# A change to a kernel

A Trainium2 kernel in Tile. Each change is traced through the code before it is run; then its result is given, and at the end why.

## The inputs

From the reference program:

~~~python
D_MODEL = 1024
BATCH = 1
SEQ = 128
DEPTH = 2
DEC_BATCH = 1
DEC_SEQ = 256
PAST_LEN = 128
GRID_W = 64
N_BRANCH = 4
BRANCH_W = 256
RET_HEADS = 4
RET_DK = 64
RET_DV = 64
S5_GROUPS = 16
S5_GROUP_CH = 16
S5_STATE = 64
GLA_HEADS = 4
GLA_DK = 32
GLA_DV = 64
GLA_RANK = 16
GLA_TAU = 16.0
NA_HEADS = 4
NA_DH = 64
NA_WIN_H = 8
NA_WIN_W = 16
D_FF = 4 * D_MODEL
CHUNK = 64
QBLOCK = 128
ROPE_BASE = 10000.0
EPS = 1e-6
IN_SIZES = (RET_HEADS * RET_DK, RET_HEADS * RET_DK, RET_HEADS * RET_DV, RET_HEADS * RET_DV,
            S5_GROUPS * S5_GROUP_CH,
            GLA_HEADS * GLA_DK, GLA_HEADS * GLA_DK, GLA_HEADS * GLA_DV, GLA_HEADS * GLA_DV, 2 * GLA_RANK,
            NA_HEADS * NA_DH, NA_HEADS * NA_DH, NA_HEADS * NA_DH)
D_IN = sum(IN_SIZES)
kernel_name = 'hybrid_diffusion_gated_branch_step'
_first_inputs = setup_inputs
_narrow_inputs = setup_inputs
~~~

The reference program's inputs, by name, type and shape:

~~~text
x_prompt: float32 [1, 128, 1024]
x_sample: float32 [1, 256, 1024]
c: float32 [1, 1024]
cache_na_k: float32 [1, 2, 128, 4, 64]
cache_na_v: float32 [1, 2, 128, 4, 64]
state_ret: float32 [1, 2, 2, 4, 64, 64]
state_s5: float32 [1, 2, 2, 16, 64, 2]
state_gla: float32 [1, 2, 2, 4, 32, 64]
c_ctx: float32 [1024]
w_ada: float32 [2, 1024, 6144]
b_ada: float32 [2, 6144]
g_norm: float32 [2, 4, 1024]
w_in: float32 [2, 1024, 2848]
ret_log_decay: float32 [2, 2, 4]
ret_gn: float32 [2, 256]
s5_lambda_re: float32 [2, 2, 16, 64]
s5_lambda_im: float32 [2, 2, 16, 64]
s5_log_dt: float32 [2, 2, 16]
s5_b_re: float32 [2, 2, 16, 64, 16]
s5_b_im: float32 [2, 2, 16, 64, 16]
s5_c_re: float32 [2, 2, 16, 16, 64]
s5_c_im: float32 [2, 2, 16, 16, 64]
s5_d: float32 [2, 256]
s5_w_glu: float32 [2, 256, 512]
s5_b_glu: float32 [2, 512]
gla_w_gate: float32 [2, 2, 16, 128]
gla_b_gate: float32 [2, 2, 128]
gla_gn: float32 [2, 256]
na_rpb: float32 [2, 4, 15, 31]
w_branch: float32 [2, 4, 256, 1024]
w_merge: float32 [2, 1024, 4096]
b_merge: float32 [2, 4096]
w_out: float32 [2, 1024, 1024]
w_mlp1: float32 [2, 1024, 4096]
w_mlp2: float32 [2, 4096, 1024]
~~~

## The kernel

This version passes the check below. Parts that the changes do not touch are left out, as marked.

~~~python
import math
from contextlib import ExitStack, contextmanager, nullcontext
from itertools import chain
import numpy as np
import concourse.bacc as bacc
import concourse.bass as bass
from concourse import bass_utils, mybir
from concourse.tile import TileContext
F32 = mybir.dt.float32
F32R = mybir.dt.float32r
I32 = mybir.dt.int32
U8 = mybir.dt.uint8
AF = mybir.ActivationFunctionType
ALU = mybir.AluOpType
ADD, SUB, MUL = ALU.add, ALU.subtract, ALU.mult
D = 1024
NCTX = 128
NLAT = 256
T = NCTX + NLAT
DEPTH = 2
KT = D // 128
EPS = 1e-6
G = 16
NB = T // 8
GRID_W = 64
_OFF = np.cumsum([0, 256, 256, 256, 256, 256, 128, 128, 256, 256, 32, 256, 256, 256])
O_RQ, O_RK, O_RV, O_RG, O_SU, O_GQ, O_GK, O_GV, O_GG, O_GLR, O_NQ, O_NK, O_NV = [int(o) for o in _OFF[:13]]
WARM = (1, 0, 0, 0, 8)
CUT1, CUT2 = 9, 9
PR_BG, PR_SET, PR_NORM = 150, 60, 400
RES_POOL = (2, 3, 4, 5, 6)
OUT_ORDER = ((0,), (2,), (1, 3), (5,), (4, 6), (7,))
OUT_POOL = (2, 5)
NORM_ORDER = "h r01 c0 c1 r2 f0 c2 f1 f2 r3 r4 l c3 r5 r6 r7 c4 f3 c5 f4 c7 f5 c6 f7 f6".split()
NW = 3
NPRE = 3
NRAW = 3
RAW4 = 4
LAG0, LAG1 = 2, 44
NA_RATE = 2
READ_LAG = 1
FOUR = ([((0, 1, 2), (k,)) for k in range(3)] + [((3,), range(3))] + [(range(4), (k,)) for k in range(3, 6)]
        + [((b,), (6, 7)) for b in range(4)])
C_GN, C_BADA, C_BMRG, C_BGLU, C_RGN, C_GGN, C_GB, C_RLC, C_RLB = 0, 32, 80, 112, 116, 118, 120, 122, 126
NCOL = 134
class Kernel:
    def __init__(self, ctx, tc, d):
        self.tc, self.nc, self.d = tc, tc.nc, d
        ent = ctx.enter_context
        self.sb = ent(tc.tile_pool(name="sb", bufs=1))
        self.ps = ent(tc.tile_pool(name="ps", bufs=1, space=bass.MemoryType.PSUM))
        self.n = 0
# ... lines 53 to 55 left out
        self.after = {}
# ... lines 57 to 64 left out
    def tile(self, tag, shape, dt=F32, bufs=1):
        self.n += 1
        return self.sb.tile(list(shape), dt, tag=tag, name=f"{tag}_{self.n}", bufs=bufs)
    def c1(self, shape=(128, T), dt=F32):
        return self.tile("c1", shape, dt, 4)
    def c3(self, shape, dt=F32):
        return self.tile("c3", shape, dt, 3)
    def g1(self, shape=(128, T), dt=F32):
        return self.tile("g1", shape, dt, 2)
    def g3(self, shape, dt=F32):
        return self.tile("g3", shape, dt, 3)
    def r3(self, shape, dt=F32):
        return self.tile("r3", shape, dt, 2)
    def mid(self, shape, dt=F32):
        return self.tile("mid", shape, dt, 3)
    def sm(self, shape, dt=F32):
        return self.tile("sm", shape, dt, 7)
    def few(self, n, dt=F32):
        return self.tile("few", [128, n], dt, 9)
    def row(self, tag, dt=F32, shape=(128, 8, T)):
        return self.tile(tag, shape, dt, 1)
    def psum(self, tag, shape, bufs):
        self.n += 1
        return self.ps.tile(list(shape), F32, tag=tag, name=f"{tag}_{self.n}", bufs=bufs)
    def mmps(self, n=T, p=128):
        return self.psum("mm", [p, n], 3)
    def xps(self, n=512, p=128):
        return self.psum("mx", [p, n], 3)
    def yps(self, n=512, p=128):
        return self.psum("my", [p, n], 2)
    def split(self, hi, lo, src):
        self.nc.scalar.copy(hi, src)
        self.nc.vector.tensor_tensor(lo, src, hi.bitcast(F32), op=SUB)
    def prefetch(self, n):
        nc = self.nc
        while len(self.loaded) < n and (self.stream or self.raws):
            self.load_raw()
            self.high()
            self.low()
    def high(self):
# ... lines 105 to 109 left out
        else:
            wh = self.tile("wh", [128, 1024], F32R, NW)
            wl = self.tile("wl", [128, 1024], F32R, NW)
# ... lines 113 to 116 left out
    def spare_w(self):
        return [self.r3([128, 1024], F32R) for _ in range(2)]
    def low(self):
        wh, wl, raw = self.half
        cols = raw.shape[-1]
        self.nc.vector.tensor_tensor(wl[:, :cols], raw, wh[:, :cols].bitcast(F32), op=SUB)
        self.loaded.append((wh, wl))
        self.load_raw()
    def load_raw(self):
        while self.stream and len(self.raws) < self.nraw:
            ap = self.stream.pop(0)
            raw = self.tile("wf", [128, 1024], bufs=NRAW)[:, :ap.shape[-1]]
            self.nc.sync.dma_start(raw, ap)
            self.raws.append(raw)
    def next_w(self, jobs=True):
        self.prefetch(NPRE)
        if jobs:
            self.step()
        return self.loaded.pop(0)
    def start(self, job, rate=1, later=0):
        self.jobs.append([job, rate, later])
        return job
    def piece(self, j):
        with self.background(j[2]) if j[2] else nullcontext():
            more = next(j[0], self) is not self
        if not more:
            self.jobs.remove(j)
        return more
    def step(self):
        for j in list(self.jobs):
            for _ in range(j[1]):
                if not self.piece(j):
                    break
    def finish(self, *jobs):
        while any(not jobs or j[0] in jobs for j in self.jobs):
            for j in list(self.jobs):
                if not jobs or j[0] in jobs:
                    self.piece(j)
    def mm3(self, out, lh, ll, rh, rl, start, stop):
        mm = self.nc.tensor.matmul
        mm(out, lh, rh, start=start, stop=False)
        mm(out, lh, rl, start=False, stop=False)
        mm(out, ll, rh, start=False, stop=stop)
    def gemm_a(self, out, xs, start=True, stop=True, m=128):
        wh, wl = self.next_w()
        for k, (xh, xl) in enumerate(xs):
            self.mm3(out, wh[:, k * m:(k + 1) * m], wl[:, k * m:(k + 1) * m], xh, xl,
                     start and k == 0, stop and k == len(xs) - 1)
    def gemm_first(self, xs, ordered=True):
        ps = [self.spare[0] if self.spare else self.mmps(), self.mmps(), self.mmps(), self.xps()[:, 0:T]]
# ... lines 167 to 191 left out
    def load(self, tag, name, shape, dt=F32, eng=None):
        t = self.tile(tag, shape, dt)
        (eng or self.nc.gpsimd).dma_start(t, self.d[name])
        return t
    def constants(self):
        nc = self.nc
        self.ident = self.load("ident", "c_ident", [128, 128], eng=nc.sync)
        self.ones = self.tile("ones", [128, 1])
        nc.vector.memset(self.ones, 1.0)
        self.negh = self.tile("negh", [128, 12])
        nc.vector.memset(self.negh, -0.5)
    def constants_late(self):
        nc = self.nc
        self.cent = self.load("cent", "c_cent", [128, 128], eng=nc.sync)
        self.perm = self.load("perm", "c_perm", [128, 128], eng=nc.sync)
        self.bones = self.load("bones", "c_bones", [128, 2], eng=nc.sync)
        gm = self.mid([128, 5, 32])
        nc.sync.dma_start(gm, self.d["c_gmask"])
        self.gmask = self.tile("gmask", [128, 5, 32], U8)
        nc.scalar.copy(self.gmask, gm)
    def exp_acc(self, out, x, n):
# ... lines 213 to 221 left out
        cs = [1.0 / math.factorial(i) for i in range(9)]
        v.tensor_scalar(p, r, cs[8], cs[7], op0=MUL, op1=ADD)
# ... lines 224 to 227 left out
        v.tensor_tensor(out, p, ki.bitcast(F32), op=MUL)
    def cmul(self, eng, ore, oim, are, aim, bre, bim, shape, tmp, conj=False):
        p, q = tmp(shape), tmp(shape)
        eng.tensor_tensor(ore, are, bre, op=MUL)
        eng.tensor_tensor(p, aim, bim, op=MUL)
        eng.tensor_tensor(oim, are, bim, op=MUL)
        eng.tensor_tensor(q, aim, bre, op=MUL)
        eng.tensor_tensor(ore, ore, p, op=ADD if conj else SUB)
        eng.tensor_tensor(oim, oim, q, op=SUB if conj else ADD)
    def s5_setup(self):
# ... lines 238 to 268 left out
        for _ in range(2):
# ... lines 270 to 290 left out
        coef = self.tile("s5coef", [128, 2, n])
# ... lines 292 to 299 left out
        mu = self.tile("s5mu", [128, 2, 2, n])
# ... lines 301 to 304 left out
        pw = self.tile("s5pw", [128, 2, n, 9])
        pv = self.tile("s5pv", [128, 2, n, 8])
# ... lines 307 to 316 left out
    def s5_part(self, l, c):
        a, dr = divmod(c, 2)
        o = dr * 8 + 2 * a
        return slice(o, o + 2), slice(l * 16 + o, l * 16 + o + 2)
# ... lines 321 to 332 left out
        for par in range(2):
# ... lines 334 to 360 left out
    def s5_readout(self, l, bc, bbd):
        nc, d = self.nc, self.d
        dg = self.tile("dg", [128, 2, 16])
# ... lines 364 to 399 left out
    def silu_c(self):
        nc = self.nc
        self.cb = [self.tile("fa", [128, D]), self.tile("fb", [128, 1536])[:, 0:D]]
        for g in range(2):
            cb, th = self.cb[g], self.mid([128, D])
            nc.sync.dma_start(cb, self.d["c2"][g:g + 1, :].to_broadcast([128, D]))
            nc.scalar.activation(th, cb, AF.Tanh, scale=0.5)
            nc.vector.scalar_tensor_tensor(cb, th, 1.0, cb, op0=ADD, op1=MUL)
    def layer_cols(self, l):
        cols = self.tile("cols", [128, NCOL], bufs=2)
        self.nc.sync.dma_start(cols, self.d["cols"][l])
        mod = self.tile("mod", [128, 48, 2], bufs=2)
        return cols, mod
    def ada_col(self, w, mod, n, turn):
        nc = self.nc
        for g in range(2):
            o = mod[:, n, g:g + 1]
            j = self.mid([128, D])
            if (turn + g) % 3 < 2:
                nc.vector.scalar_tensor_tensor(j, w, 0.5, self.cb[g], op0=MUL, op1=MUL, accum_out=o)
            else:
                nc.gpsimd.tensor_tensor(j, w, self.cb[g], op=MUL)
                nc.scalar.activation(j, j, AF.Copy, scale=0.5, accum_out=o)
    def ada(self, l, cm, first, count):
        nc = self.nc
        cols, mod = cm
        for n in range(first, first + count):
            w = self.r3([128, D])
            nc.sync.dma_start(w, self.d["w_ada"][l, n])
            self.ada_col(w, mod, n, 2 * n)
            yield
        fs = slice(first, first + count)
        b = cols[:, C_BADA + first:C_BADA + first + count].unsqueeze(2).to_broadcast([128, count, 2])
        nc.vector.tensor_tensor(mod[:, fs], mod[:, fs], b, op=ADD)
    def ada_load(self, t):
        ws = []
        for n in (2 * t, 2 * t + 1):
            if n < 12 and n % 3 == 0:
                self.w_rows = self.row("r" + "ABCD"[n // 3], shape=(128, 3, 4, 2, 128))
            w = self.w_rows[:, n % 3] if n < 12 else (self.r3 if n < 14 else self.mid)([128, 4, 2, 128])
            self.nc.sync.dma_start(w, self.d["w_ada0"][t, n % 2])
            ws.append(w)
        return ws
    def ada_first(self, rb):
        nc = self.nc
        self.cols, self.mod = cols, mod = self.cm[0]
        fb = self.tile("fb", [128, 1536])
        cs, sel = fb[:, 0:256].rearrange("p (k m) -> p k m", k=8), fb[:, 256:260]
# ... lines 448 to 455 left out
        for _ in range(3):
# ... lines 457 to 475 left out
        scale = self.tile("ma0", [128, 8, 2], bufs=2)
# ... lines 477 to 480 left out
        for t in range(KT):
            with self.first():
# ... lines 483 to 487 left out
                res = self.tile("fa", [128, D])[:, t * 128:(t + 1) * 128]
# ... lines 489 to 498 left out
    def mod_scale(self, tag, part, gn, plus1, half):
        v = self.nc.vector
        o = self.tile(tag, [128, 8, 2], bufs=2)
        gb = self.cols[:, C_GN + 8 * gn:C_GN + 8 * gn + 8].unsqueeze(2).to_broadcast([128, 8, 2])
        with self.first():
            v.scalar_tensor_tensor(o, self.mod[:, 8 * part:8 * part + 8], 1.0 if plus1 else 0.0, gb, op0=ADD, op1=MUL)
            if half:
                v.tensor_scalar(o, o, 0.5, None, op0=MUL)
        return o
    def colsum(self, ps, sq, first, last):
        for i in range(3):
            self.nc.tensor.matmul(ps[:, i * 128:(i + 1) * 128], sq[:, i * 128:(i + 1) * 128],
                                  self.ones.to_broadcast([128, 128]), start=first and i == 0, stop=last and i == 2)
    def sums(self, ps):
        return ps[:, 0:T].rearrange("p (i n) -> p i n", n=128)[:, :, 0]
    def rstd(self, src):
        r = self.few(3)
        self.nc.gpsimd.tensor_tensor(r, src, self.negh[:, 0:3], op=ALU.pow)
        return r
    def spread(self, r, out=None):
        out = self.xps() if out is None else out
        for i in range(3):
            self.nc.tensor.matmul(out[:, i * 128:(i + 1) * 128], r[:, i:i + 1].to_broadcast([128, 128]), self.ident,
                                  start=True, stop=True)
        return out[:, 0:T]
    def first(self):
        return self.tc.high_priority(PR_NORM)
    def no_sync(self, i, before):
        info = mybir.DependencyInfo(mybir.DependencyClass.NoSync, mybir.DependencyReason.DATA)
        self.tc.add_manual_dep(i, before, info, reason="order")
    def traced(self):
        return self.nc.cur_bb.bb.instructions
    @contextmanager
    def in_order(self):
        traced = self.traced()
        n = len(traced)
        yield
        nc = self.nc
        last = {e.engine: None for e in (nc.tensor, nc.vector, nc.scalar, nc.gpsimd)}
        for j, i in enumerate(traced[n:], n):
            if i.engine in last and (i.engine != nc.tensor.engine or j >= self.dry):
                if last[i.engine]:
                    self.no_sync(i, last[i.engine])
                last[i.engine] = i.name
        self.after = last
    @contextmanager
    def background(self, later):
        traced = self.traced()
        n = len(traced)
        self.tc.cur_priority += later
        yield
        self.tc.cur_priority -= later
        for i in traced[n:]:
            if self.after.get(i.engine):
                self.no_sync(i, self.after[i.engine])
    def hold(self):
        e = (self.nc.vector.engine, self.nc.scalar.engine, self.nc.gpsimd.engine)
        self.after = {i.engine: i.name for i in self.traced() if i.engine in e}
# ... lines 557 to 561 left out
        for c, cs in ((0, slice(0, NCTX)), (1, slice(NCTX, T))):
# ... lines 563 to 570 left out
    def run_dry(self, x):
        self.dry = len(self.traced())
        self.spare = (self.mmps(), x) if x is not None else None
    def warm(self, n):
        if self.spare:
            ps, x = self.spare
            for _ in range(n):
                self.nc.tensor.matmul(ps, self.loaded[0][0][:, 0:128], x, start=True, stop=True)
    def norm_first(self, x, tmp):
        nc = self.nc
        ps = self.xps()
# ... lines 582 to 587 left out
        self.ms = self.tile("ms", [128, 3], bufs=2)
# ... lines 589 to 592 left out
    def add_residual(self, ks, e):
        for k in ks:
            e.tensor_tensor(self.m[:, k], self.m[:, k], self.rb1[e is self.nc.vector], op=MUL)
        for k in ks:
            e.tensor_tensor(self.x[:, k], self.x[:, k], self.m[:, k], op=ADD)
    def residual(self, a, more):
# ... lines 599 to 619 left out
        rb = self.spread(r1)
# ... lines 621 to 625 left out
        q, b, v2, ms = self.few(3), self.few(3), self.few(3), self.tile("ms", [128, 3], bufs=2)
# ... lines 627 to 629 left out
        v.tensor_tensor(ms, self.sums(t2), b, op=MUL)
# ... lines 631 to 633 left out
        rb = self.spread(self.rstd(v2))
        self.warm(WARM[4])
        return rb
    def apply_norm(self, rb, scale, shift, order, fast=0, late=()):
        nc = self.nc
        V, P, A = nc.vector, nc.gpsimd, nc.scalar
# ... lines 640 to 642 left out
        def c(k):
            for g, cs in groups:
                V.scalar_tensor_tensor(u[:, k, cs], x[:, k, cs], scale[:, k, g:g + 1], rb[:, cs], op0=MUL, op1=MUL)
            for g, cs in groups:
                if g and k == fast:
                    V.tensor_scalar(hh[:, k, cs], u[:, k, cs], shift[:, k, g:g + 1], None, op0=ADD)
                else:
                    A.activation(hh[:, k, cs], u[:, k, cs], AF.Identity, bias=shift[:, k, g:g + 1])
        def f(k):
            for g, cs in groups:
                V.scalar_tensor_tensor(hl[:, k, cs], u[:, k, cs], shift[:, k, g:g + 1], hh[:, k, cs].bitcast(F32),
                                       op0=ADD, op1=SUB)
        def h():
            self.extra += late
            self.high()
        def r(*ks):
            self.add_residual(ks, P if ks[0] in RES_POOL else V)
# ... lines 660 to 662 left out
    def gate_silu(self, o, hs):
        nc = self.nc
        for i in range(2):
            ps = self.mmps()
            self.gemm_a(ps, hs)
            th = self.c1()
            nc.scalar.activation(th, ps, AF.Tanh, scale=0.5)
            nc.vector.scalar_tensor_tensor(o[:, i], th, 1.0, ps, op0=ADD, op1=MUL)
    def gemm_v(self, o, hs):
        nc = self.nc
        ps = [self.mmps(256) for _ in range(3)]
# ... lines 674 to 684 left out
    def put_branches(self):
        self.brh, self.brl = self.row("rE", F32R), self.row("rX", F32R)
        for br in (1, 3, 0, 2):
            for i in range(2):
                self.split(self.brh[:, 2 * br + i], self.brl[:, 2 * br + i], self.out[br][:, i])
    def head_norm(self, o, gate, gn):
        nc = self.nc
        vps = self.xps()
        for i in range(2):
            ps = self.xps()
            nc.tensor.matmul(ps[:, 0:T], self.cent, o[:, i], start=True, stop=True)
            sq = self.c1()
            nc.scalar.activation(sq, ps[:, 0:T], AF.Square)
            nc.vector.tensor_copy(o[:, i], ps[:, 0:T])
            for j in range(3):
                nc.tensor.matmul(vps[:, i * 6 + 2 * j:i * 6 + 2 * j + 2], sq[:, j * 128:(j + 1) * 128], self.bones,
                                 start=True, stop=True)
        r = self.few(12)
        nc.vector.tensor_scalar(r, vps[:, 0:12], EPS, None, op0=ADD)
        nc.gpsimd.tensor_tensor(r, r, self.negh, op=ALU.pow)
        for i in range(2):
            ps = self.xps()
            for j in range(3):
                for par in range(2):
                    c = i * 6 + 2 * j + par
                    nc.tensor.matmul(ps[64 * par:64 * par + 64, j * 128:(j + 1) * 128], r[:, c:c + 1].to_broadcast([128, 64]),
                                     self.ident, start=True, stop=True)
            nc.vector.tensor_tensor(o[:, i], o[:, i], ps[:, 0:T], op=MUL)
            nc.vector.scalar_tensor_tensor(o[:, i], o[:, i], gn[:, i:i + 1], gate[:, i], op0=MUL, op1=MUL)
    def s5_in(self, l, first):
# ... lines 715 to 723 left out
        self.u8 = self.tile("u8", [128, G, NB])
# ... lines 725 to 731 left out
        vs, xs = vx[:, 0], vx[:, 1]
# ... lines 733 to 753 left out
        vs, xs = self.s5_vx[:, 0], self.s5_vx[:, 1]
        xbd = self.row("rB", shape=(128, 2, 2, 16, NB))
        for par in range(2):
# ... lines 757 to 780 left out
        for par in range(2):
# ... lines 782 to 839 left out
    def gla_in(self, l, hs):
# ... lines 841 to 857 left out
        ps = self.mmps()
        self.gemm_a(ps, hs)
        nc.scalar.mul(self.gq, ps, 32 ** -0.5)
        ps = self.mmps()
        self.gemm_a(ps, hs)
        nc.scalar.copy(self.gk, ps)
        ps = self.mmps(T, 32)
        self.gemm_a(ps, hs, m=32)
# ... lines 866 to 875 left out
        nc.scalar.activation(az, az, AF.Exp, scale=-1.0)
        nc.scalar.activation(az, az, AF.Ln, bias=1.0)
        rs = self.g3([128, 774])
        nc.gpsimd.memset(rs, 1.0)
        nc.gpsimd.memset(rs.rearrange("p (a n) -> p a n", n=129)[:, :, 0:1], 0.0)
        for dr in range(2):
            nc.vector.tensor_tensor(la[:, dr, :, 1:129], la[:, dr, :, 1:129],
                                    az[:, dr].rearrange("p (a b) -> p a b", b=128), op=SUB)
        nc.vector.tensor_tensor_scan(cum, rs, la.rearrange("p a b c -> p (a b c)"), 0.0, MUL, ADD)
    def gla_mix(self, l):
        nc = self.nc
        V, P, A = nc.vector, nc.gpsimd, nc.scalar
        cum, v = self.gcum, self.gv
        q, k = self.gq, self.gk
        qbd = self.qbd
        own = self.ra[:, 0:1536].rearrange("p (i h n) -> p i h n", i=3, h=4)
        far = self.ra[:, 1536:2560].rearrange("p (i h n) -> p i h n", i=2, h=4)
        near = self.gnear
        heads = [slice(32 * h, 32 * h + 32) for h in range(4)]
        def grams(ps, kx, i, w, flip):
            for b in range(128 // w):
                o = i * 128 + w * (b ^ flip)
                nc.tensor.matmul(ps[w * b:w * b + w], kx[:, i * 128 + w * b:i * 128 + w * b + w], qbd[:, :, o:o + w],
                                 start=True, stop=True, tile_position=(0, w * b))
        def decays(lv):
            s = 1 << lv
            nb = 64 // s
            sh = [128, 3, nb, s]
# ... lines 904 to 912 left out
            V.tensor_tensor(e5[:, 1, :, :, 0], em, eb[:, :, :, 0], op=SUB)
            A.activation(ex, ex, AF.Exp, scale=1.0 / 16.0)
            return ex
        for h in range(4):
            A.copy(qbd[heads[h], h], q[heads[h]])
        ex = decays(0)
        ps = self.xps()
        for i in range(3):
            grams(ps[:, i * 128:(i + 1) * 128], k, i, 32, 0)
        A.mul(near, ps[:, 0:T].rearrange("p (a n) -> p a n", n=32), 2.0)
        yield
        for lv in range(7):
            nxt = decays(lv + 1) if lv < 6 else None
            kx = self.g1()
            V.tensor_tensor(kx, k, ex[:, 0], op=MUL)
            for h in range(4):
                V.tensor_tensor(qbd[heads[h], h], q[heads[h]], ex[heads[h], 1], op=MUL)
            ex = nxt
            if lv < 6:
                ps = self.xps()
                for i in range(3):
                    grams(ps[:, i * 128:(i + 1) * 128], kx, i, 32, lv // 5)
                pv = ps[:, 0:T].rearrange("p (a n) -> p a n", n=32)
                if lv < 5:
                    V.copy_predicated(near, self.gmask[:, lv].unsqueeze(1).to_broadcast([128, 12, 32]), pv)
                else:
                    for b in range(4):
                        r, c = slice(32 * b, 32 * b + 32), slice(32 * (b ^ 1), 32 * (b ^ 1) + 32)
                        A.copy(own[r, :, :, c], pv[r].rearrange("p (i h) n -> p i h n", h=4))
            else:
                for i in range(3):
                    ps = self.xps(256)
                    grams(ps, kx, i, 64, 1)
                    for b in range(2):
                        r, c = slice(64 * b, 64 * b + 64), slice(64 - 64 * b, 128 - 64 * b)
                        A.copy(own[r, i, :, c], ps[r].rearrange("p (h n) -> p h n", h=4))
            yield
        for b in range(4):
            r = slice(32 * b, 32 * b + 32)
            A.copy(own[r, :, :, r], near[r].rearrange("p (i h) n -> p i h n", h=4))
        sh = [128, 3, 128]
        fi, eb = cum[:, 0, :, 1:129], cum[:, 1, :, 0:128]
# ... lines 955 to 958 left out
        V.tensor_tensor(qf[:, 1].rearrange("p (i s) -> p i s", i=3), ee, eb, op=SUB)
        A.activation(kf[:, 0], kf[:, 0], AF.Exp, scale=1.0 / 16.0)
        A.activation(kf[:, 1].rearrange("p (i s) -> p i s", i=3), eb, AF.Exp, scale=1.0 / 16.0)
        A.activation(qf[:, 0].rearrange("p (i s) -> p i s", i=3), fi, AF.Exp, scale=1.0 / 16.0)
        A.activation(qf[:, 1], qf[:, 1], AF.Exp, scale=1.0 / 16.0)
        V.tensor_tensor(kf, kf, k.unsqueeze(1).to_broadcast([128, 2, T]), op=MUL)
        V.tensor_tensor(qf, qf, q.unsqueeze(1).to_broadcast([128, 2, T]), op=MUL)
        tot = self.tile("tot", [128, 2])
        A.activation(tot[:, 0:1], cum[:, 0, 1, 128:129], AF.Exp, scale=1.0 / 16.0)
        A.activation(tot[:, 1:2], cum[:, 1, 2, 128:129], AF.Exp, scale=1.0 / 16.0)
        s0 = self.g3([128, 2, 256])
        P.dma_start(s0, self.d["st_gla"][l])
        for kt, qt, dr in ((1, 2, 0), (2, 1, 1)):
            cs = slice(qt * 128, (qt + 1) * 128)
            for h in range(4):
                A.copy(qbd[heads[h], h, cs], qf[heads[h], dr, cs])
            ps = self.xps()
            nc.tensor.matmul(ps, kf[:, dr, kt * 128:(kt + 1) * 128], qbd[:, :, cs], start=True, stop=True)
            A.copy(far[:, kt - 1], ps.rearrange("p (h n) -> p h n", n=128))
        yield
        for dr in range(2):
            ps = self.xps()
            nc.tensor.transpose(ps[:, 0:128], kf[:, dr, 0:128], self.ident)
            kt = self.g1([128, 128])
            A.copy(kt, ps[:, 0:128])
            ps = self.xps()
            nc.tensor.matmul(ps[:, 0:256], kt, v[:, 0], start=True, stop=True)
            so = self.g1([128, 256])
            A.copy(so, ps[:, 0:256])
            P.dma_start(self.d["o_gla"][l, dr], so)
        V.tensor_scalar(qf[:, 0, 256:384], qf[:, 0, 256:384], tot[:, 0:1], None, op0=MUL)
        V.tensor_scalar(qf[:, 1, 128:256], qf[:, 1, 128:256], tot[:, 1:2], None, op0=MUL)
        o = self.g3([128, 2, T])
        tl = [slice(i * 128, (i + 1) * 128) for i in range(3)]
        for pr in range(2):
            ps = self.xps()
            for dr in range(2):
                nc.tensor.matmul(ps[:, 128:384], s0[:, dr, pr * 128:(pr + 1) * 128], qf[:, dr, 128:384],
                                 start=dr == 0, stop=False)
            for par in range(2):
                h = 2 * pr + par
                r = slice(64 * par, 64 * par + 64)
                hv = v[:, :, h * 64:(h + 1) * 64]
                for i in range(3):
                    nc.tensor.matmul(ps[r, tl[i]], hv[:, i], own[:, i, h], start=False, stop=False)
                for i in (1, 2):
                    nc.tensor.matmul(ps[r, tl[3 - i]], hv[:, i], far[:, i - 1, h], start=False, stop=i == 2)
            A.copy(o[:, pr], ps[:, 0:T])
        yield
        self.head_norm(o, self.gg, self.ggn_h)
        yield
        self.out[2] = o
    def ret_in(self, hs):
        nc = self.nc
        ft = self.row("rD", shape=(128, 3072))
        f = [ft[:, i * 768:(i + 1) * 768] for i in range(4)]
        rope = self.r3([128, 2, NLAT])
        nc.sync.dma_start(rope, self.d["c_rope"])
        self.rq, self.rk = (a.rearrange("p (a n) -> p a n", a=2) for a in f[0:2])
        self.rv = f[2].rearrange("p (a n) -> p a n", a=3)
        self.rg = f[3].rearrange("p (a n) -> p a n", a=2)
        for dst, sc in ((self.rq, 1.0), (self.rk, 0.125)):
            for pr in range(2):
                ps = self.mmps()
                self.gemm_a(ps, hs)
                raw = dst[:, pr]
                nc.scalar.mul(raw, ps, sc)
                pp = self.xps()
                nc.tensor.matmul(pp[:, 0:NLAT], self.perm, raw[:, NCTX:T], start=True, stop=True)
                m, c = self.c1([128, NLAT]), self.c1([128, NLAT])
                nc.vector.tensor_tensor(m, pp[:, 0:NLAT], rope[:, 1], op=MUL)
                nc.vector.tensor_tensor(c, raw[:, NCTX:T], rope[:, 0], op=MUL)
                nc.vector.tensor_tensor(raw[:, NCTX:T], c, m, op=ADD)
        self.gemm_v(self.rv, hs)
        self.gate_silu(self.rg, hs)
    def ret_mix(self, l):
        nc = self.nc
        V, A = nc.vector, nc.scalar
        v, q, k = self.rv, self.rq, self.rk
        rs = self.tile("rs", [128, 768])
        s0 = rs[:, 0:512].rearrange("p (a d n) -> p a d n", a=2, d=2)
        sout = rs[:, 512:768].rearrange("p (a d n) -> p a d n", a=2, d=2)
        nc.gpsimd.dma_start(s0, self.d["st_ret"][l])
        u = self.ra[:, 2560:2817]
        nc.gpsimd.dma_start(u, self.d["c_up"])
        for pr in range(2):
            lg = [self.cols[:, C_RLC + 2 * dr + pr:C_RLC + 2 * dr + pr + 1] for dr in range(2)]
            tb = self.r3([128, 768])
            qt = tb[:, 0:512].rearrange("p (d n) -> p d n", d=2)
            kt = tb[:, 512:768].rearrange("p (d n) -> p d n", d=2)
            A.activation(qt[:, 0], u[:, 1:257], AF.Exp, scale=lg[0])
            A.activation(qt[:, 1], u[:, 256:0:-1], AF.Exp, scale=lg[1])
            A.activation(kt[:, 0], u[:, 127::-1], AF.Exp, scale=lg[0])
            A.activation(kt[:, 1], u[:, 0:128], AF.Exp, scale=lg[1])
            V.tensor_tensor(qt, qt, q[:, pr, NCTX:T].unsqueeze(1).to_broadcast([128, 2, NLAT]), op=MUL)
            V.tensor_tensor(kt, kt, k[:, pr, 0:NCTX].unsqueeze(1).to_broadcast([128, 2, NCTX]), op=MUL)
            for dr in range(2):
                ps = self.xps(128)
                nc.tensor.transpose(ps, kt[:, dr], self.ident)
                kx = self.c1([128, 128])
                A.copy(kx, ps)
                ps = self.xps(128)
                nc.tensor.matmul(ps, kx, v[:, 0, pr * 128:(pr + 1) * 128], start=True, stop=True)
                for par in range(2):
                    r = slice(64 * par, 64 * par + 64)
                    A.copy(sout[r, pr, dr], ps[r, 64 * par:64 * par + 64])
            yield
            po = self.yps()
            for dr in range(2):
                nc.tensor.matmul(po[:, 128:384], s0[:, pr, dr], qt[:, dr], start=dr == 0, stop=False)
            for par in range(2):
                h = 2 * pr + par
                r = slice(64 * par, 64 * par + 64)
                b = [self.cols[:, C_RLB + 4 * dr + h:C_RLB + 4 * dr + h + 1] for dr in range(2)]
                rd, rn = self.c1(), self.c1()
                V.tensor_scalar(rd, self.delta, 0.0, b[0], op0=ALU.max, op1=MUL)
                V.tensor_scalar(rn, self.delta, 0.0, b[1], op0=ALU.min, op1=MUL)
                V.tensor_tensor(rd, rd, rn, op=SUB)
                A.activation(rd, rd, AF.Exp)
                V.tensor_tensor(rd[:, 128:256], rd[:, 128:256], self.ident, op=ADD)
                pc = self.xps(128)
                nc.tensor.matmul(pc, k[r, pr, 0:NCTX], q[r, pr, 0:NCTX], start=True, stop=True)
                ps = self.xps()
                for n, i in enumerate((2, 1)):
                    nc.tensor.matmul(ps[:, n * 256:(n + 1) * 256], k[r, pr, i * 128:(i + 1) * 128], q[r, pr, NCTX:T],
                                     start=True, stop=True)
                sl = self.r3([128, 640])
                V.tensor_tensor(sl[:, 512:640], pc, rd[:, 128:256], op=MUL)
                for n in range(2):
                    V.tensor_tensor(sl[:, n * 256:(n + 1) * 256], ps[:, n * 256:(n + 1) * 256],
                                    rd[:, n * 128:n * 128 + 256], op=MUL)
                hv = v[:, :, h * 64:(h + 1) * 64]
                nc.tensor.matmul(po[r, 0:128], hv[:, 0], sl[:, 512:640], start=False, stop=False)
                nc.tensor.matmul(po[r, 128:384], hv[:, 2], sl[:, 0:256], start=False, stop=False)
                nc.tensor.matmul(po[r, 128:384], hv[:, 1], sl[:, 256:512], start=False, stop=True)
            A.copy(q[:, pr], po[:, 0:T])
            yield
        nc.gpsimd.dma_start(self.d["o_ret"][l], sout)
        self.head_norm(q, self.rg, self.rgn_h)
        yield
        self.out[0] = q
    def na_in(self, l, hs, first):
        nc = self.nc
        self.ft = self.row("rE", shape=(128, 3072))
        self.nk = self.tile("fa", [128, 2, 512])
        fb = self.tile("fb", [128, 1536])
        self.nq = fb[:, 0:768].rearrange("p (a n) -> p a n", a=2)
        self.nv = fb[:, 768:1536].rearrange("p (a n) -> p a n", a=3)
        nc.gpsimd.dma_start(self.nk[:, :, T:512], self.d["na_k"][l])
        for i in range(2):
            ps = first[i] if i < len(first) else self.mmps()
            if i >= len(first):
                self.gemm_a(ps, hs)
            with self.first():
                nc.scalar.mul(self.nq[:, i], ps, 0.125)
            if i < len(first) and l == 0:
                self.behind = self.traced()[-1].name
        for pr in range(2):
            ps = self.mmps()
            self.gemm_a(ps, hs)
            with self.first():
                nc.scalar.copy(self.nk[:, pr, 0:T], ps)
        self.gemm_v(self.nv, hs)
        nc.gpsimd.dma_start(self.d["o_nk"][l], self.nk[:, :, 0:NCTX])
        nc.gpsimd.dma_start(self.d["o_nv"][l], self.nv[:, 0])
    def na_mix(self, l):
        nc = self.nc
        V, A = nc.vector, nc.scalar
        q, k, v = self.nq, self.nk, self.nv
        cv = self.ft[:, 2694:2950]
        nc.gpsimd.dma_start(cv, self.d["na_v"][l])
        rb = self.row("rB", shape=(128, 3072))
        unit = 0
        for pr in range(2):
            for i in range(3):
                for par in range(2):
                    h = 2 * pr + par
                    r = slice(64 * par, 64 * par + 64)
                    n = 384 if i else 128
                    o = 1024 * (unit % 3)
                    unit += 1
                    s, pT, bias = rb[:, o:o + n], rb[:, o + 384:o + 384 + n], rb[:, o + 768:o + 1024]
                    ps = self.yps()
                    nc.tensor.matmul(ps[:, 0:n], q[r, pr, 128 * i:128 * (i + 1)], k[r, pr, 128:512] if i else k[r, pr, 0:128],
                                     start=True, stop=True)
                    if i:
                        nc.sync.dma_start(bias, self.d["na_bias"][l, pr, :, par, i - 1])
                        V.tensor_tensor(s[:, 0:256], ps[:, 0:256], bias, op=ADD)
                        A.copy(s[:, 256:384], ps[:, 256:384])
                    else:
                        A.copy(s, ps[:, 0:n])
                    mx, sm, rs = self.few(1), self.few(1), self.few(1)
                    V.tensor_reduce(mx, s, axis=mybir.AxisListType.X, op=ALU.max, negate=True)
                    A.activation(s, s, AF.Exp, bias=mx, accum_out=sm)
                    V.reciprocal(rs, sm)
                    V.tensor_scalar(s, s, rs, None, op0=MUL)
                    yield
                    pt = self.yps()
                    for j in range(n // 128):
                        nc.tensor.transpose(pt[:, j * 128:(j + 1) * 128], s[:, j * 128:(j + 1) * 128], self.ident)
                    A.copy(pT, pt[:, 0:n])
                    vs = [v[:, 1], v[:, 2], cv] if i else [v[:, 0]]
                    for j, lv in enumerate(vs):
                        nc.tensor.matmul(pt[r, 384:512], lv[:, h * 64:(h + 1) * 64], pT[:, j * 128:(j + 1) * 128],
                                         start=j == 0, stop=j == len(vs) - 1)
                    A.copy(q[r, pr, 128 * i:128 * (i + 1)], pt[r, 384:512])
                    yield
        self.out[3] = q
    def gates(self, tag, j, hs):
        nc = self.nc
        gt = self.row(tag)
        for e in range(2):
            for n in range(4):
                ps = self.mmps()
                self.gemm_a(ps, hs)
                c = n * 8 + 2 * j + e
                nc.scalar.activation(gt[:, e * 4 + n], ps, AF.Tanh, scale=0.5, bias=self.bmrg_h[:, c:c + 1])
        return gt
    def up(self, dt, gt, mgh, mgl):
        nc = self.nc
        wh, wl = self.next_w(jobs=False)
        us = []
        for n in range(4):
            ps = self.mmps()
            for k in range(2):
                ws = slice((2 * n + k) * 128, (2 * n + k + 1) * 128)
                self.mm3(ps, wh[:, ws], wl[:, ws], self.brh[:, 2 * n + k], self.brl[:, 2 * n + k], k == 0, k == 1)
            u = self.c1()
            with self.first():
                nc.vector.scalar_tensor_tensor(u, gt[:, (dt % 2) * 4 + n], 1.0, ps, op0=ADD, op1=MUL)
            us.append(u)
        nc.gpsimd.tensor_tensor(us[0], us[0], us[1], op=ADD)
        nc.gpsimd.tensor_tensor(us[2], us[2], us[3], op=ADD)
        nc.vector.tensor_tensor(us[0], us[0], us[2], op=ADD)
        self.split(mgh[:, dt], mgl[:, dt], us[0])
    def mixers(self, l, hs, hook, first):
        first = self.s5_in(l, first or self.gemm_first(hs))
        hook("s5")
        self.na_in(l, hs, first)
        na = self.start(self.na_mix(l), NA_RATE)
        self.gla_in(l, hs)
        self.gemm_v(self.gv, hs)
# ... lines 1201 to 1230 left out
    def out_proj(self, l, mg):
        nc, d = self.nc, self.d
        self.x = self.row("rX")
        for k in range(KT):
            nc.sync.dma_start(self.x[:, k], d["x"][k] if l == 0 else d["x_mid"][k])
        g1 = self.mod_scale("mg1", 2, 1, False, True)
        self.m = self.row("rE")
        a = self.row("rB")
        with ExitStack() as chain:
            for k in range(KT):
                ps = self.mmps()
                if k == KT - 3:
                    self.finish()
                    self.extra.append(self.spare_w())
                self.gemm_a(ps, mg)
                if k >= KT - 3:
# ... lines 1247 to 1254 left out
            with self.first():
                rb = self.residual(a, True)
                self.hh, self.hl = self.row("hh", F32R), self.row("hl", F32R)
                return self.apply_norm(rb, *norm, NORM_ORDER, late=[self.spare_w()])
    def mlp_up(self, half, hs):
        nc = self.nc
# ... lines 1261 to 1274 left out
    def mlp_down(self, half, hh, norm):
        nc = self.nc
        f = self.m
        if half == 1:
            g2 = self.mod_scale("mg2", 5, 3, False, False)
            a = self.row("hl")
        with ExitStack() as chain:
# ... lines 1282 to 1321 left out
    def norm(self, l, part):
        self.cols, self.mod = self.cm[l]
        return (self.mod_scale(f"ma{part}", part + 1, 2 * part // 3, True, False), self.mod[:, 8 * part:8 * part + 8])
# ... lines 1325 to 1344 left out
    def _half(self, tag, c, n):
        o = self.tile(tag, [128, n], bufs=2)
        self.nc.vector.tensor_scalar(o, self.cols[:, c:c + n], 0.5, None, op0=MUL)
        return o
    def weights(self, l):
        d = self.d
        out = list(d["w_in"][l, i] for i in range(22))
        out = out[0:2] + out[8:14] + out[2:4] + [d["w_glr"][l]] + out[4:8] + out[14:]
        mrg = [d["w_merge"][l, i] for i in range(32)]
        br = [d["w_branch"][l, i] for i in range(8)]
        out += mrg[0:16] + br[0:2] + mrg[16:24] + br[2:4] + mrg[24:32] + br[4:8]
        out += [d["w_out"][l, i] for i in range(8)]
        for half in range(2):
            out += [d["w_mlp1"][l, half * 16 + i] for i in range(16)]
            out += [d["w_mlp2"][l, half, k, s] for k in range(8) for s in range(2)]
        return out
# ... lines 1361 to 1404 left out
def body(tc, d):
    with ExitStack() as ctx:
        dram = ctx.enter_context(tc.tile_pool(name="dram", bufs=1, space=bass.MemoryType.DRAM))
        for k, s in SCRATCH.items():
            d[k] = dram.tile(list(s), F32, tag=k, name=k)
        Kernel(ctx, tc, d).run()
def _blocks(w):
    k, n = w.shape
    return np.ascontiguousarray(w.reshape(k // 128, 128, n // 128, 128).transpose(2, 1, 0, 3)).reshape(n // 128, 128, k)
# ... lines 1414 to 1438 left out
    for lv in range(5):
# ... lines 1440 to 1443 left out
def _bias_index():
    t = np.arange(NLAT)
    r, c = t // GRID_W, t % GRID_W
    cs = np.clip(c - 8, 0, GRID_W - 16)
    ok = (c[None] >= cs[:, None]) & (c[None] < cs[:, None] + 16)
    ri = r[None] - r[:, None] + 7
    ci = np.clip(c[None] - c[:, None] + 15, 0, 30)
    return np.where(ok, ri * 31 + ci, 15 * 31)
def layout(i):
# ... lines 1453 to 1459 left out
    L = DEPTH
    def colz(v):
        return v.reshape(-1, 128).T
# ... lines 1463 to 1477 left out
    def tok(w):
        return w.reshape(2, 4, 128, 256).transpose(0, 2, 1, 3).reshape(2, 128, 1024)
    def wi(l, o, n):
        return i["w_in"][l][:, o:o + n]
# ... lines 1482 to 1503 left out
    def st(v):
        return v.reshape(L, 2, 8, 2, 64).transpose(3, 4, 0, 1, 2).reshape(128, L * 16)
# ... lines 1506 to 1522 left out
    for par in range(2):
# ... lines 1524 to 1536 left out
OUTS = {
# ... lines 1538 to 1540 left out
SCRATCH = {
# ... lines 1542 to 1544 left out
def unlayout(r):
    y = r["o_x"].reshape(D, T).T
    nk = r["o_nk"].transpose(0, 3, 2, 1).reshape(DEPTH, NCTX, 4, 64)
    nv = r["o_nv"].reshape(DEPTH, NCTX, 4, 64)
    ret = r["o_ret"].reshape(DEPTH, 2, 64, 2, 2, 64).transpose(0, 4, 3, 1, 2, 5).reshape(DEPTH, 2, 4, 64, 64)
    s5 = r["o_s5"].reshape(DEPTH, 2, 64, 2, 2, 8).transpose(0, 4, 5, 1, 2, 3).reshape(DEPTH, 2, 16, 64, 2)
    gl = r["o_gla"].reshape(DEPTH, 2, 4, 32, 4, 64)
    gl = np.stack([gl[:, :, h, :, h] for h in range(4)], 2)
    c = np.ascontiguousarray
    return (c(y[None, :NCTX]), c(y[None, NCTX:]), c(nk[None]), c(nv[None]), c(ret[None]), c(s5[None]), c(gl[None]))
def kernel(**inputs):
# ... lines 1556 to 1558 left out
    for k, v in a.items():
        d[k] = nc.dram_tensor(k, list(v.shape), mybir.dt.from_np(v.dtype), kind="ExternalInput").ap()
    for k, s in OUTS.items():
        d[k] = nc.dram_tensor(k, list(s), F32, kind="ExternalOutput").ap()
# ... lines 1563 to 1569 left out
~~~

## The check

Each version is built for the chip and then run in the instruction-level simulator with its race detector on. The run must end, and the outputs must be finite and agree with the reference within bounds. A version can fail by a data race, a semaphore race, a deadlock, NaN or inf, wrong values, a read of memory that it has not written, or a refusal by the build. The simulator fills memory that was never written with NaN and refuses most reads of bytes that still belong to an earlier tile. Tile gives a tile its slot at its first write; tiles of one tag take their slots in the order in which the code first writes them, while other ready work may be reordered; a deadlock over slots is found when the kernel is built.

## Change 1, to the kernel above

~~~diff
--- before.py
+++ after.py
@@ -37,7 +37,7 @@
 NRAW = 3
 RAW4 = 4
 LAG0, LAG1 = 2, 44
-NA_RATE = 2
+NA_RATE = 1
 READ_LAG = 1
 FOUR = ([((0, 1, 2), (k,)) for k in range(3)] + [((3,), range(3))] + [(range(4), (k,)) for k in range(3, 6)]
         + [((b,), (6, 7)) for b in range(4)])
@@ -995,14 +995,12 @@
             for dr in range(2):
                 nc.tensor.matmul(ps[:, 128:384], s0[:, dr, pr * 128:(pr + 1) * 128], qf[:, dr, 128:384],
                                  start=dr == 0, stop=False)
-            for par in range(2):
-                h = 2 * pr + par
-                r = slice(64 * par, 64 * par + 64)
-                hv = v[:, :, h * 64:(h + 1) * 64]
-                for i in range(3):
-                    nc.tensor.matmul(ps[r, tl[i]], hv[:, i], own[:, i, h], start=False, stop=False)
-                for i in (1, 2):
-                    nc.tensor.matmul(ps[r, tl[3 - i]], hv[:, i], far[:, i - 1, h], start=False, stop=i == 2)
+            for i, other in ((0, False), (1, False), (2, False), (1, True), (2, True)):
+                for par in range(2):
+                    h = 2 * pr + par
+                    o2, a = (tl[3 - i], far[:, i - 1, h]) if other else (tl[i], own[:, i, h])
+                    nc.tensor.matmul(ps[64 * par:64 * par + 64, o2], v[:, i, h * 64:(h + 1) * 64], a,
+                                     start=False, stop=other and i == 2)
             A.copy(o[:, pr], ps[:, 0:T])
         yield
         self.head_norm(o, self.gg, self.ggn_h)
@@ -1066,9 +1064,17 @@
             po = self.yps()
             for dr in range(2):
                 nc.tensor.matmul(po[:, 128:384], s0[:, pr, dr], qt[:, dr], start=dr == 0, stop=False)
+            r = [slice(64 * par, 64 * par + 64) for par in range(2)]
+            pc, sl = [self.xps(128) for _ in range(2)], []
+            for par in range(2):
+                nc.tensor.matmul(pc[par], k[r[par], pr, 0:NCTX], q[r[par], pr, 0:NCTX], start=True, stop=True)
+            ps = [self.xps(), self.yps()]
+            for n, i in enumerate((2, 1)):
+                for par in range(2):
+                    nc.tensor.matmul(ps[par][:, n * 256:(n + 1) * 256], k[r[par], pr, i * 128:(i + 1) * 128],
+                                     q[r[par], pr, NCTX:T], start=True, stop=True)
             for par in range(2):
                 h = 2 * pr + par
-                r = slice(64 * par, 64 * par + 64)
                 b = [self.cols[:, C_RLB + 4 * dr + h:C_RLB + 4 * dr + h + 1] for dr in range(2)]
                 rd, rn = self.c1(), self.c1()
                 V.tensor_scalar(rd, self.delta, 0.0, b[0], op0=ALU.max, op1=MUL)
@@ -1076,21 +1082,17 @@
                 V.tensor_tensor(rd, rd, rn, op=SUB)
                 A.activation(rd, rd, AF.Exp)
                 V.tensor_tensor(rd[:, 128:256], rd[:, 128:256], self.ident, op=ADD)
-                pc = self.xps(128)
-                nc.tensor.matmul(pc, k[r, pr, 0:NCTX], q[r, pr, 0:NCTX], start=True, stop=True)
-                ps = self.xps()
-                for n, i in enumerate((2, 1)):
-                    nc.tensor.matmul(ps[:, n * 256:(n + 1) * 256], k[r, pr, i * 128:(i + 1) * 128], q[r, pr, NCTX:T],
-                                     start=True, stop=True)
-                sl = self.r3([128, 640])
-                V.tensor_tensor(sl[:, 512:640], pc, rd[:, 128:256], op=MUL)
+                sl.append(self.r3([128, 640]))
+                V.tensor_tensor(sl[par][:, 512:640], pc[par], rd[:, 128:256], op=MUL)
                 for n in range(2):
-                    V.tensor_tensor(sl[:, n * 256:(n + 1) * 256], ps[:, n * 256:(n + 1) * 256],
+                    V.tensor_tensor(sl[par][:, n * 256:(n + 1) * 256], ps[par][:, n * 256:(n + 1) * 256],
                                     rd[:, n * 128:n * 128 + 256], op=MUL)
-                hv = v[:, :, h * 64:(h + 1) * 64]
-                nc.tensor.matmul(po[r, 0:128], hv[:, 0], sl[:, 512:640], start=False, stop=False)
-                nc.tensor.matmul(po[r, 128:384], hv[:, 2], sl[:, 0:256], start=False, stop=False)
-                nc.tensor.matmul(po[r, 128:384], hv[:, 1], sl[:, 256:512], start=False, stop=True)
+            yield
+            for i, cs, ss in ((0, slice(0, 128), slice(512, 640)), (2, slice(128, 384), slice(0, 256)),
+                              (1, slice(128, 384), slice(256, 512))):
+                for par in range(2):
+                    h = 2 * pr + par
+                    nc.tensor.matmul(po[r[par], cs], v[:, i, h * 64:(h + 1) * 64], sl[par][:, ss], start=False, stop=i == 1)
             A.copy(q[:, pr], po[:, 0:T])
             yield
         nc.gpsimd.dma_start(self.d["o_ret"][l], sout)
@@ -1128,41 +1130,49 @@
         cv = self.ft[:, 2694:2950]
         nc.gpsimd.dma_start(cv, self.d["na_v"][l])
         rb = self.row("rB", shape=(128, 3072))
-        unit = 0
-        for pr in range(2):
-            for i in range(3):
+        for u in range(6):
+            pr, i = divmod(u, 3)
+            n = 384 if i else 128
+            qs = slice(128 * i, 128 * (i + 1))
+            w = [rb[:, o:o + 1024] for o in (0, 1024)]
+            s = [t[:, 0:n] for t in w]
+            ps = [self.yps() for _ in w]
+            for par in range(2):
+                r = slice(64 * par, 64 * par + 64)
+                nc.tensor.matmul(ps[par][:, 0:n], q[r, pr, qs], k[r, pr, 128:512] if i else k[r, pr, 0:128],
+                                 start=True, stop=True)
+            for par in range(2):
+                if i:
+                    bias = rb[:, 2048 + 256 * (2 * (u % 2) + par):][:, 0:256]
+                    nc.sync.dma_start(bias, self.d["na_bias"][l, pr, :, par, i - 1])
+                    V.tensor_tensor(s[par][:, 0:256], ps[par][:, 0:256], bias, op=ADD)
+                    A.copy(s[par][:, 256:384], ps[par][:, 256:384])
+                else:
+                    A.copy(s[par], ps[par][:, 0:n])
+            mx, sm, rs = self.few(2), self.few(2), self.few(2)
+            for par in range(2):
+                c = slice(par, par + 1)
+                V.tensor_reduce(mx[:, c], s[par], axis=mybir.AxisListType.X, op=ALU.max, negate=True)
+                A.activation(s[par], s[par], AF.Exp, bias=mx[:, c], accum_out=sm[:, c])
+            for par in range(2):
+                c = slice(par, par + 1)
+                V.reciprocal(rs[:, c], sm[:, c])
+                V.tensor_scalar(s[par], s[par], rs[:, c], None, op0=MUL)
+            yield
+            pt = [self.yps() for _ in w]
+            pT = [t[:, 384:384 + n] for t in w]
+            for par in range(2):
+                for j in range(n // 128):
+                    nc.tensor.transpose(pt[par][:, j * 128:(j + 1) * 128], s[par][:, j * 128:(j + 1) * 128], self.ident)
+                A.copy(pT[par], pt[par][:, 0:n])
+            vs = [v[:, 1], v[:, 2], cv] if i else [v[:, 0]]
+            for j, lv in enumerate(vs):
                 for par in range(2):
                     h = 2 * pr + par
-                    r = slice(64 * par, 64 * par + 64)
-                    n = 384 if i else 128
-                    o = 1024 * (unit % 3)
-                    unit += 1
-                    s, pT, bias = rb[:, o:o + n], rb[:, o + 384:o + 384 + n], rb[:, o + 768:o + 1024]
-                    ps = self.yps()
-                    nc.tensor.matmul(ps[:, 0:n], q[r, pr, 128 * i:128 * (i + 1)], k[r, pr, 128:512] if i else k[r, pr, 0:128],
-                                     start=True, stop=True)
-                    if i:
-                        nc.sync.dma_start(bias, self.d["na_bias"][l, pr, :, par, i - 1])
-                        V.tensor_tensor(s[:, 0:256], ps[:, 0:256], bias, op=ADD)
-                        A.copy(s[:, 256:384], ps[:, 256:384])
-                    else:
-                        A.copy(s, ps[:, 0:n])
-                    mx, sm, rs = self.few(1), self.few(1), self.few(1)
-                    V.tensor_reduce(mx, s, axis=mybir.AxisListType.X, op=ALU.max, negate=True)
-                    A.activation(s, s, AF.Exp, bias=mx, accum_out=sm)
-                    V.reciprocal(rs, sm)
-                    V.tensor_scalar(s, s, rs, None, op0=MUL)
-                    yield
-                    pt = self.yps()
-                    for j in range(n // 128):
-                        nc.tensor.transpose(pt[:, j * 128:(j + 1) * 128], s[:, j * 128:(j + 1) * 128], self.ident)
-                    A.copy(pT, pt[:, 0:n])
-                    vs = [v[:, 1], v[:, 2], cv] if i else [v[:, 0]]
-                    for j, lv in enumerate(vs):
-                        nc.tensor.matmul(pt[r, 384:512], lv[:, h * 64:(h + 1) * 64], pT[:, j * 128:(j + 1) * 128],
-                                         start=j == 0, stop=j == len(vs) - 1)
-                    A.copy(q[r, pr, 128 * i:128 * (i + 1)], pt[r, 384:512])
-                    yield
+                    nc.tensor.matmul(pt[0][64 * par:64 * par + 64, 384:512], lv[:, h * 64:(h + 1) * 64],
+                                     pT[par][:, j * 128:(j + 1) * 128], start=j == 0, stop=j == len(vs) - 1)
+            A.copy(q[:, pr, qs], pt[0][:, 384:512])
+            yield
         self.out[3] = q
     def gates(self, tag, j, hs):
         nc = self.nc
~~~

### Trace

1. The hunks, in order.
 - `NA_RATE` goes from 2 to 1.
 - `gla_mix`: the loop over `(i, other)` becomes outer and `par` inner, writing the same `ps` (tag mx).
 - `ret_mix`, first part: two `pc` tiles (mx), `ps = [xps, yps]` (mx, my), with the score matmuls issued in pairs.
 - `ret_mix`, second part: `sl` becomes two r3 tiles, a `yield` is added, then the `po` matmuls run with `par` inner.
 - `na_mix`: six paired units, two `ps` and two `pt` (my), regions of `rb`, `few(2)`, and one output copy.

2. Does the rate change alter when `na_mix` ends? The old job yielded 2 × 12 = 24 times, two per `step`, so step 13 met the end. The new one yields 2 × 6 = 12 times, one per step, and also ends at step 13. The point at which `self.out[3]` is set is unchanged in steps.

3. `gla_mix`, `pr` = 0. The opening matmul with `start=dr == 0` covers 128 partitions and columns 128:384. By the Trainium skill's PSUM page, it clears the written-bits of the whole bank over all four quadrants.
 - i=0 then overwrites columns 0:128, for partitions 0:64 and then 64:128.
 - i=1 and i=2 add onto 128:256 and 256:384. Then far block 0 adds to `tl[2]` and far block 1 to `tl[1]`.
 - Each output in 128:384 still receives state, own, far, in the old order.
 - A 64-row output is two whole quadrants, so `par` 0 sets no bits belonging to `par` 1. `v[:, i, h*64:(h+1)*64]` equals the old `hv[:, i]`. All operands here have K = 128, so no two row tiles share the bank.
 Sums and bits are sound.

4. `ret_mix` scores: do the two row tiles share a bank? For `par` 0 the operands are partitions 0:64, and for `par` 1 they are 64:128, which are different row tiles. Outputs are `pc[0]`, `pc[1]`, `ps[0]` and `ps[1]`, four separate tiles, and PSUM tiles are padded to a bank. `par` 0 writes only `pc[0]` and `ps[0]`. The second `start=True` into `ps[par]`, at columns 256:512, clears bits but not data, and nothing adds to columns 0:256. The collision question closes on `ps[par][:, n * 256:(n + 1) * 256]`.

5. Slots for those tiles. mx has 3: `pc[0]`, `pc[1]` and `ps[0]` may take all of them. `pc[0]` is freed by `V.tensor_tensor(sl[par][:, 512:640], pc[par], ...)`, which needs no later mx tile. my has 2: `po` and `ps[1]`. `ps[1]` is freed by its two multiplies, while `po` lives across the new yield.
 r3 has 2. `tb` occupies one until the transposes of `kt` and the two `s0` matmuls into `po`, all ahead of `sl`. Then `sl[0]` and `sl[1]` fill both. The next pair's `tb` waits for the final `po` matmuls, which need no new r3 tile. No cycle arises inside the job.

6. Could another job during the new yield lock against `po`? Suppose a `na_mix` piece came there: `ps[0]` takes the slot of the retired `ps[1]`, and `ps[1]` waits until `ps[0]` or `po` is freed. `po` needs only `sl`, `v` and its copy, none of them behind a my allocation, so it can be issued ahead. `pt[0]` does need `pt[1]`, since its `par` 1 matmul reads `pT[1]`. The two are written consecutively, and any earlier `po` can drain alone. An explicit trace-order chain on TensorE could change that. The printed `in_order` imposes one, but the printed `out_proj` calls `self.finish()` before its last columns. Its other uses, and the my users in the S5 parts and `mixers`, are left out, so nothing is concluded from them.
 gla works in mx, and its tiles are read inside their own piece, so the `sl` wait does not depend on them for ever.

7. `po` accumulation, `pr` = 0. The start on 128:384 clears the bank's bits on all partitions. i=0 overwrites 0:128, then i=2 and i=1 add into 128:384. `sl[par]` slices 512:640, 0:256 and 256:512 match the old three products. `A.copy(q[:, pr], po[:, 0:T])` follows all six, and the score matmuls have already read `q[r[par], pr]`. `r` is rebuilt as a list after the inner loop's slice, in every `pr`. `rd` and `rn` (c1, 4 slots) are used up before the yield. Names and order close.

8. `na_mix` regions of `rb`, 3072 wide. `s[par]` is 0:n of each 1024 block, and `pT[par]` is 384:384+n, up to 768. Bias starts for odd u are 2560 and 2816, for even u 2048 and 2304; the last ends at 3072, inside the tile.
 - u=0: i=0, n=128, no bias, and `A.copy(s[par], ...)` fills all 128 columns.
 - u=1: n=384, with the add filling 0:256 and the copy 256:384.
 - u=5: `pr`=1, i=2, bias from 2560.
 - Reuse of `s` and `pT` by the next unit touches the same tile, which Tile's access history orders.
 `mx`, `sm` and `rs` have each column written before it is read; three few tiles of 9 slots serve a unit. No unwritten byte is read.

9. my slots in a unit: `ps[0]` and `ps[1]` fill both and are released once `s` is filled. `pt[0]` and `pt[1]` then take them. `pt[1]` is freed by the `pT[1]` copy, `pt[0]` by the output copy. Two slots suffice exactly.

10. The riskiest access is `pt[0][64 * par:..., 384:512]` with `start=j == 0` for both `par`, interleaved. Does the `par` 1 start erase the `par` 0 sum? `par` 0 covers quadrants 0 and 1, `par` 1 quadrants 2 and 3. The skill's PSUM page says groups in different quadrants of one bank are independent, and that a start clears only the quadrants written. With j=0,1,2 each half sums its own three products.
 Could the `par` 1 matmul run ahead of the `pt[0]` transposes, whose clears span all quadrants? It reads `pT[1]` alone, but it writes the bank that `A.copy(pT[par], pt[par][:, 0:n])` reads for `par` 0. Tile serializes same-bank accesses of two engines, and that copy follows the transposes. This suspicion closes. Both matmuls have K = 128, so they are column tiles of one row tile, which may share a bank.

11. `A.copy(q[:, pr, qs], pt[0][:, 384:512])` overwrites queries read only by this unit's score matmuls, for both heads. Later units use other `pr` or `qs`. Keys and values are untouched, so the in-place output closes.

12. Weighing: no certain fault was found. The riskiest new access is the interleaved pair of groups in `pt[0]`, closed by `64 * par:64 * par + 64` keeping them in separate quadrants. The remaining doubt is a slot deadlock on my or r3 through lines left out, with `po` and `sl` now held over a yield; no printed line forms such a cycle. The forecast is a pass.

Verdict before the run: it passes the check (chance of passing: 77 in 100).

### Result

The version passed the check. It also gave the right result on a Trainium2 chip.

## Why change 1 passed

A near version failed with a data race:

~~~text
PsumBankConflict: PSUM bank conflict (core 0): PE WRITE(mx_487_2733) and the earlier PE WRITE(mx_487_2733) both use PSUM bank 0, partitions 0-31, and nothing orders them: the earlier instruction is PE instruction #1137 and engine PE is only synchronized with PE instructions through #1124. PSUM collision: two Tensor Engine matmuls from different row tiles (stationary operands at SBUF partitions 0 and 64, tiling mode 64x128) write the same PSUM bank quadrant (partitions 0-127 and 0-127) without ordering. The PE array runs different row tiles of one tiling mode concurrently; on trn2 this is NRT error 1004 (PSUM_COLLISION) at 4 or more fp32 columns per matmul and silently wrong sums at 1-2 colum [cut]
~~~

From that version to this one:

~~~diff
--- before.py
+++ after.py
@@ -1066,14 +1066,12 @@
                 nc.tensor.matmul(po[:, 128:384], s0[:, pr, dr], qt[:, dr], start=dr == 0, stop=False)
             r = [slice(64 * par, 64 * par + 64) for par in range(2)]
-            pc, ps, sl = self.xps(256), [self.xps() for _ in range(2)], []
-            def gram(o, par, i):
-                cs = slice(NCTX, T) if i else slice(0, NCTX)
-                nc.tensor.matmul(o, k[r[par], pr, i * 128:(i + 1) * 128], q[r[par], pr, cs], start=True, stop=True)
-            gram(pc[:, 0:128], 0, 0)
-            gram(ps[1][:, 0:256], 1, 2)
-            gram(ps[0][:, 0:256], 0, 2)
-            gram(pc[:, 128:256], 1, 0)
-            gram(ps[0][:, 256:512], 0, 1)
-            gram(ps[1][:, 256:512], 1, 1)
+            pc, sl = [self.xps(128) for _ in range(2)], []
+            for par in range(2):
+                nc.tensor.matmul(pc[par], k[r[par], pr, 0:NCTX], q[r[par], pr, 0:NCTX], start=True, stop=True)
+            ps = [self.xps(), self.yps()]
+            for n, i in enumerate((2, 1)):
+                for par in range(2):
+                    nc.tensor.matmul(ps[par][:, n * 256:(n + 1) * 256], k[r[par], pr, i * 128:(i + 1) * 128],
+                                     q[r[par], pr, NCTX:T], start=True, stop=True)
             for par in range(2):
                 h = 2 * pr + par
@@ -1086,5 +1084,5 @@
                 V.tensor_tensor(rd[:, 128:256], rd[:, 128:256], self.ident, op=ADD)
                 sl.append(self.r3([128, 640]))
-                V.tensor_tensor(sl[par][:, 512:640], pc[:, par * 128:(par + 1) * 128], rd[:, 128:256], op=MUL)
+                V.tensor_tensor(sl[par][:, 512:640], pc[par], rd[:, 128:256], op=MUL)
                 for n in range(2):
                     V.tensor_tensor(sl[par][:, n * 256:(n + 1) * 256], ps[par][:, n * 256:(n + 1) * 256],
~~~

The riskiest place is the score block of `ret_mix`. Its operands `k[r[par], ...]` and `q[r[par], ...]` start at SBUF partition 0 for one `par` and 64 for the other, so paired matmuls sit in different row tiles. The Trainium skill's PSUM page says two TensorE writes from different row tiles of one tiling mode into one bank quadrant collide when they run at the same time, and Tile's queue order does not order them.

What keeps it right is `pc, sl = [self.xps(128) for _ in range(2)], []` with `ps = [self.xps(), self.yps()]`: four PSUM tiles, each padded to a bank, each written by one `par` only.

The near version had one `pc = self.xps(256)`, written by `gram(pc[:, 0:128], 0, 0)` and `gram(pc[:, 128:256], 1, 0)`. Disjoint columns do not help, since the rule is per bank quadrant. Its message names one mx tile, stationary operands at partitions 0 and 64, and an earlier write by PE instruction #1137, while PE is synchronized with PE instructions only through #1124. The message does not name `pc`, but likely that is it: `ps[0]` and `ps[1]` each took one `par` there too.

The matmuls into `po`, `pt` and the `gla_mix` `ps` contract over 128 partitions, so no row tiles differ. The 64-row outputs of the two heads lie in separate quadrants.

The trace in hindsight. The forecast was right. Step 4 decided it: it separated the two row tiles, listed four output tiles and noted that `par` 0 writes only `pc[0]` and `ps[0]`. Step 12 ranked `pt[0]` as riskiest; the near run points to the step 4 place instead.

Recounted: 24 yields at two per step and 12 at one both end at step 13; the bias slices end at 3072; six `po` products; three mx tiles and one my tile in the score block, with `po` as the second my tile.

Step 6 rested on left-out job scheduling and other users of my. The pass settles that doubt, and the r3 one, for the build and simulator; the chip run gave right values as well.

To carry over. When matmuls contracting over 64 partitions are paired to run together, check that operands starting at SBUF partitions 0 and 64 never write one PSUM bank quadrant unordered, even in disjoint columns.
